# A change to a kernel

A Trainium2 kernel in Tile for eight cores. Each change is traced through the code before it is run; then its result is given, and at the end why.

## The inputs

From the reference program:

~~~python
D_MODEL = 1024
BATCH = 1
SEQ = 1024
DEPTH = 1
GRID_W = 64
CTX_LEN = 256
N_FOURIER_GROUPS = 4
FOURIER_GROUP_W = 128
FOURIER_W = N_FOURIER_GROUPS * FOURIER_GROUP_W
N_HEADS = 8
QK_NOPE = 64
QK_ROPE = 32
HEAD_QK = QK_NOPE + QK_ROPE
V_DIM = 64
Q_LORA = 256
KV_LORA = 128
MLA_W = N_HEADS * V_DIM
N_BRANCH = 2
D_FF = 4 * D_MODEL
D_IN = FOURIER_W + Q_LORA + KV_LORA + QK_ROPE + N_BRANCH * D_MODEL
ROPE_THETA = 10000.0
Q_BLOCK = 128
EPS = 1e-6
kernel_name = "hybrid_fourier_mla_dit_block"
_drawn_inputs = setup_float32
def setup_float32(seed: int = 0) -> dict:
    key = jax.random.key(0)
    ks = jax.random.split(key, 24)
    D, L = D_MODEL, DEPTH
    def w(k, shape, fan_in, mult=1.0):
        return jax.random.normal(k, shape, jnp.float32) * (mult * fan_in ** -0.5)
    def gain(k, shape):
        return 1.0 + 0.05 * jax.random.normal(k, shape, jnp.float32)
    return {
        "x": jax.random.normal(ks[0], (BATCH, SEQ, D), jnp.float32),
        "c": jax.random.normal(ks[1], (BATCH, D), jnp.float32),
        "ctx": jax.random.normal(ks[2], (BATCH, CTX_LEN, D), jnp.float32),
        "c_ctx": jax.random.normal(ks[3], (D,), jnp.float32),
        "ada_w": w(ks[4], (L, D, 6 * D), D, 0.5),
        "ada_b": 0.02 * jax.random.normal(ks[5], (L, 6 * D), jnp.float32),
        "norm1_g": gain(ks[6], (L, D)),
        "norm2_g": gain(ks[7], (L, D)),
        "w_in": w(ks[8], (L, D, D_IN), D),
        "b_gate": 0.02 * jax.random.normal(ks[9], (L, N_BRANCH * D), jnp.float32),
        "w_fourier": w(ks[10], (L, FOURIER_W, D), FOURIER_W),
        "q_norm_g": gain(ks[11], (L, Q_LORA)),
        "w_qb": w(ks[12], (L, Q_LORA, N_HEADS * HEAD_QK), Q_LORA),
        "kv_norm_g": gain(ks[13], (L, KV_LORA)),
        "w_kvb": w(ks[14], (L, KV_LORA, N_HEADS * (QK_NOPE + V_DIM)), KV_LORA),
        "q_gain": gain(ks[15], (L, HEAD_QK)),
        "k_gain": gain(ks[16], (L, HEAD_QK)),
        "w_mla_o": w(ks[17], (L, MLA_W, D), MLA_W),
        "w_out": w(ks[18], (L, D, D), D),
        "w_up": w(ks[19], (L, D, D_FF), D),
        "w_down": w(ks[20], (L, D_FF, D), D_FF),
    }
def setup_float32(seed=0):
    import zlib
    import numpy as np
    out = dict(_drawn_inputs(seed))
    spreads = {}
    factors = {'ctx': 8.0,
     'c_ctx': 6.662,
     'norm1_g': 7.972,
     'b_gate': 23.109,
     'q_norm_g': 8.0,
     'w_qb': 3.945,
     'kv_norm_g': 8.0,
     'q_gain': 8.0,
     'k_gain': 8.0,
     'norm2_g': 4.965}
    for name, (base, spread) in spreads.items():
        noise = np.random.default_rng([zlib.crc32(name.encode()), seed]).standard_normal(out[name].shape)
        drawn = base * np.exp(spread * noise) if base else spread * noise
        out[name] = __import__('jax').numpy.asarray(drawn.astype(out[name].dtype))
    for name, factor in factors.items():
        out[name] = (out[name] * factor).astype(out[name].dtype)
    return out
def setup_inputs():
    return {k: jnp.asarray(v).astype(jnp.bfloat16) for k, v in setup_float32(0).items()}
~~~

## The kernel

This version passes the check below. Parts that the changes do not touch are left out, as marked.

~~~python
import numpy as np
import ml_dtypes
import concourse.bass as bass
from concourse import mybir
BF = mybir.dt.bfloat16
F32 = mybir.dt.float32
F16 = mybir.dt.float16
ACTF = mybir.ActivationFunctionType
ALU = mybir.AluOpType
AX = mybir.AxisListType
CORES = ("core_a", "core_b", "hbm")
KB = 1024
def input_shard_spec():
    return {
        "x": (None, CORES, None),
        "ctx": (None, CORES, None),
        "c": (None, CORES),
        "c_ctx": (CORES,),
        "ada_w": (None, CORES, None),
        "w_qb": (None, None, CORES),
        "w_kvb": (None, None, CORES),
        "w_up": (None, None, CORES),
    }
def rope_tables():
    n = np.arange(1024)
    row, col = (n // 64).astype(np.float32), (n % 64).astype(np.float32)
    freqs = (10000.0 ** (-np.arange(8, dtype=np.float32) / 8)).astype(np.float32)
    ar, ac = row[:, None] * freqs[None], col[:, None] * freqs[None]
    ang = np.concatenate([ar, ar, ac, ac], axis=-1)
    return np.cos(ang).astype(np.float32), np.sin(ang).astype(np.float32)
def constants():
    cos, sin = rope_tables()
# ... lines 33 to 37 left out
    for i in range(32):
        if i < 16:
            xr[64 + i] = cos[rows, i]
            xr[96 + i] = sin[rows, i] * sgn[i]
        else:
            yc[64 + i] = cos[cols, i]
            yc[96 + i] = sin[cols, i] * sgn[i]
# ... lines 45 to 49 left out
    for p in range(8):
        for e in range(2):
            k = slice(128 * p + e, 128 * p + 128, 2)
            cs[p, :, 128 * e : 128 * e + 64] = cn[:512, k]
            cs[p, :, 128 * e + 64 : 128 * e + 128] = sn[:512, k]
# ... lines 55 to 64 left out
    cbh = np.concatenate([ident.astype(np.float16).view(np.uint16), cb.astype(ml_dtypes.bfloat16).view(np.uint16)], axis=1)
    return ktab, qtab, cs.astype(np.float16), cbh.view(ml_dtypes.bfloat16), ch.astype(np.float16)
def kernel(tc, ins, outs):
    nc = tc.nc
    ET = mybir.EngineType
    with tc.manual_schedule(engines={ET.PE, ET.Activation, ET.DVE}):
        _block(tc, nc, ins, outs)
def _block(tc, nc, ins, outs):
    G = [list(range(8))]
# ... lines 74 to 79 left out
    PE, ACT, DVE, POOL, SP = nc.tensor, nc.scalar, nc.vector, nc.gpsimd, nc.sync
    SYNC = mybir.DependencyInfo(mybir.DependencyClass.Sync, mybir.DependencyReason.DATA)
    MUL, ADD, SUB, MAX, MIN = ALU.mult, ALU.add, ALU.subtract, ALU.max, ALU.min
# ... lines 83 to 87 left out
    ):
        def at(shape, dt, name, kb):
            return arena.tile(shape, dt, name=name, offset=int(kb * KB))
        def ps(name, tag, dt=F32):
            bufs = {"s": 3, "t": 2, "f": 2, "v": 1}[tag]
            return psp.tile([128, 512 if dt == F32 else 1024], dt, name=name, tag=tag, bufs=bufs)
        w_g = [at([128, 8, 512], BF, f"w_g{i}", kb) for i, kb in enumerate([0, 8, 16, 80])]
        rsa = at([128, 1024], F32, "rsa", 24)
        g2r = at([128, 1024], F32, "g2r", 28)
# ... lines 97 to 110 left out
        junk1 = at([128, 1024], BF, "junk1", 100)
        snf = at([128, 512], F16, "snf", 102)
        CS = at([128, 4, 256], F16, "CS", 104)
        sd = [[at([128, 4, 256], F16, f"sd{h}{e}", 92 + 4 * h + 2 * e) for e in range(2)] for h in range(2)]
        ZT = at([128, 4, 256], F16, "ZT", 108)
        snk = at([128, 320], F16, "snk", 110)
# ... lines 117 to 122 left out
        U = [at([128, 512], F16, f"U{i}", 122 + i) for i in range(2)]
# ... lines 124 to 144 left out
        xk = at([128, 2560], BF, "xk", 167)
        gf = xf[:].bitcast(F16).rearrange("p (r f) -> p r f", r=8)
        gq = xq[:].bitcast(F16).rearrange("p (r f) -> p r f", r=8)
        gk = xk[:].bitcast(F16).rearrange("p (r f) -> p r f", r=8)
# ... lines 149 to 152 left out
        mp1a = shp.tile([128, 8, 32], F32, name="mp1a")
        mp2a = shp.tile([128, 8, 32], F32, name="mp2a")
        hla = shp.tile([64, 8, 128], BF, name="hla")
        gatt = shp.tile([128, 8, 64], F16, name="gatt")
        cbh = mp.tile([128, 384], BF, name="cbh")
        chh = mp.tile([128, 352], F16, name="chh")
        idh, ident, sel = cbh[:, 0:128].bitcast(F16), cbh[:, 128:256], cbh[:, 256:384]
        C128, nS128, comb = chh[:, 0:128], chh[:, 128:256], chh[:, 256:352]
        nident_t = mp.tile([128, 128], BF, name="nident")
        ones_t = mp.tile([128, 128], BF, name="ones")
        nident, ones = nident_t[:], ones_t[:]
        csil = mp.tile([128, 2], BF, name="csil")
        vecA = mp.tile([56, 128], BF, name="vecA")
        vecs = mp.tile([97, 128], BF, name="vecs")
        qtab = mp.tile([128, 80], F32, name="qtab")
        ktab = mp.tile([128, 64], F32, name="ktab")
        wq = mp.tile([128, 2, 128], BF, name="wq")
        wkv = mp.tile([128, 128], BF, name="wkv")
        loads = []
        def wload(out, in_, depth=3):
            d = SP.dma_start(out=out, in_=in_)
            if len(loads) >= depth:
                tc.add_manual_dep(d.ins, loads[-depth].ins.name, SYNC, reason="prefetch depth")
            loads.append(d)
            return d
        def rows(src):
            return src.rearrange("(r f) -> r f", f=128)
        def kpn(src):
            return src.rearrange("(k p) n -> p k n", p=128)
        SP.dma_start(out=csil[:, 0:1], in_=ins["c"][0].unsqueeze(1))
        ACT.dma_start(out=csil[:, 1:2], in_=ins["c_ctx"][:].unsqueeze(1))
        ACT.preload_act_table_set("natural_log_exp_and_others")
        wload(x_sb[:], ins["x"][0], depth=9)
        for i in range(2):
            wload(ada1[:, 1024 * i : 1024 * i + 1024], ins["ada_w"][0][:, 1024 * i : 1024 * i + 1024], depth=9)
        wload(ctx_sb[:], ins["ctx"][0], depth=9)
        SP.dma_start(out=cbh[:], in_=cbh_d[:, :])
        pid = SP.partition_id()
        eps = mp.tile([128, 4], F32, name="eps")
        bc32 = mp.tile([64, 128], BF, name="bc32")
# ... lines 193 to 199 left out
        ss1 = mp.tile([128, 2], F32, name="ss1")
        ss2 = mp.tile([128, 3], F32, name="ss2")
        st = mp.tile([128, 224], F16, name="st")
        sc = mp.tile([32, 224], F16, name="sc")
        kT = mp.tile([97, 1280], F16, name="kT")
        qT = mp.tile([97, 1024], F16, name="qT")
        V = mp.tile([128, 10, 65], BF, name="V")
# ... lines 207 to 217 left out
        ) as cc:
            sem = list(cc.sems)
            def gather(dst, src, s, pat="R p f -> S p R f"):
                inc = cc.remote_dma_broadcast_einops(dst, src, remote_sem=sem[s], repeat=pat)
                cc.wait_inc(sem[s], inc, acquire=[dst])
            POOL.dma_start(out=vecA[0:48, :], in_=rows(ins["ada_b"][0]))
            POOL.dma_start(out=vecA[48:56, :], in_=rows(ins["norm1_g"][0]))
            POOL.dma_start(out=vecs[83:84, 0:96], in_=ins["k_gain"][0:1, :])
            POOL.dma_start(out=vecs[82:83, :], in_=rows(ins["kv_norm_g"][0]))
            POOL.dma_start(out=vecs[80:82, :], in_=rows(ins["q_norm_g"][0]))
            POOL.dma_start(out=vecs[96:97, 0:96], in_=ins["q_gain"][0:1, :])
            POOL.dma_start(out=vecs[64:80, :], in_=rows(ins["b_gate"][0]))
            POOL.dma_start(out=vecs[0:8, :], in_=rows(ins["norm2_g"][0]))
            win = kpn(ins["w_in"][0])
            def load_qkv(i):
                return wload(w_qkv[:, 2 * i : 2 * i + 2, :], win[:, 2 * i : 2 * i + 2, 512:928], depth=9)
            for i in range(2):
                load_qkv(i)
            wu_d, wd_d = kpn(ins["w_up"][0]), kpn(ins["w_down"][0])
            ce = mp.tile([128, 2], F32, name="ce")
            csl = mp.tile([128, 2], F16, name="csl")
            ACT.activation(out=ce[:], in_=csil[:], func=ACTF.Exp, scale=-1.0)
            DVE.tensor_scalar(out=ce[:], in0=ce[:], scalar1=1.0, scalar2=None, op0=ADD)
            DVE.reciprocal(out=ce[:], in_=ce[:])
            DVE.tensor_tensor(out=csl[:], in0=ce[:], in1=csil[:], op=MUL)
            def warm_pe(n):
                warm = ps("warm", "s")
                for _ in range(n):
                    PE.matmul(warm[:], lhsT=x_sb[:, 0:128], rhs=x_sb[:, 0:512], start=True, stop=True)
            warm_pe(2)
            mps1 = ps("mps1", "f")
            for j in range(16):
                PE.matmul(mps1[:, 2 * j : 2 * j + 2], lhsT=ada1[:, 128 * j : 128 * j + 128], rhs=csl[:], start=True, stop=True)
            mp1 = mp.tile([128, 32], F32, name="mp1")
            mp1_w = DVE.tensor_copy(out=mp1[:], in_=mps1[:, 0:32])
            gather(mp1a[:], mp1[:], 0)
            def late_load(out, in_):
                d = POOL.dma_start(out=out, in_=in_)
                tc.add_manual_dep(d.ins, mp1_w.ins.name, SYNC, reason="gather first")
            for i in range(2, 4):
                d = load_qkv(i)
                tc.add_manual_dep(d.ins, mp1_w.ins.name, SYNC, reason="gather first")
            late_load(out=wkv[:], in_=ins["w_kvb"][0])
            late_load(out=wq[:, :, 0:96], in_=kpn(ins["w_qb"][0]))
            late_load(out=qtab[:], in_=qtab_d[:, :])
            late_load(out=chh[:], in_=chh_d[:, :])
            POOL.tensor_scalar(out=nident, in0=ident, scalar1=-1.0, scalar2=None, op0=MUL)
            for i in range(4):
                d = wload(w_f[:, 2 * i : 2 * i + 2, :], win[:, 2 * i : 2 * i + 2, 0:512])
                if i == 0:
                    tc.add_manual_dep(d.ins, mp1_w.ins.name, SYNC, reason="gather first")
            SP.dma_start(out=ktab[:], in_=ktab_d[bass.ds(pid * 128, 128), :])
            def load_g(c, i):
                return wload(w_g[c][:, 2 * i : 2 * i + 2, :], win[:, 2 * i : 2 * i + 2, 928 + 512 * c : 1440 + 512 * c], depth=4 if c > 1 else 3)
            for i in range(1):
                load_g(0, i)
            ssc = mp.tile([32, 1], F32, name="ssc")
            def rstd(out, bias, **kw):
                ACT.activation(out=out, in_=out, func=ACTF.Ln, bias=bias)
                ACT.activation(out=out, in_=out, func=ACTF.Exp, scale=-0.5)
            ACT.activation(out=junk1[:], in_=x_sb[:], func=ACTF.Square, scale=1.0 / 32.0, accum_out=ss1[:, 0:1])
            rstd(ss1[:, 0:1], eps[:, 0:1])
            ACT.activation(out=junk1[0:32, :], in_=ctx_sb[:], func=ACTF.Square, scale=1.0 / 32.0, accum_out=ssc[:])
            rstd(ssc[:], eps[0:32, 0:1])
            DVE.tensor_scalar(out=xn[:], in0=x_sb[:], scalar1=ss1[:, 0:1], scalar2=None, op0=MUL)
            ACT.activation(out=ctxn[:], in_=ctx_sb[:], func=ACTF.Copy, scale=ssc[:, 0:1])
            warm_pe(2)
            vTA = mp.tile([128, 56], F32, name="vTA")
            vpa = ps("vpa", "v", BF)
            PE.transpose(vpa[:, 0:56], vecA[:], ident[0:56, 0:56])
            DVE.tensor_copy(out=vTA[:], in_=vpa[:, 0:56])
            tps = [ps(f"tp_xn{i}", "t", F16) for i in range(2)]
            for k in range(8):
                PE.transpose(tps[k % 2][:, 128 * (k // 2) : 128 * (k // 2) + 128], xn[:, 128 * k : 128 * k + 128], idh)
            warm_pe(2)
            md1 = mp.tile([128, 32], F32, name="md1")
            DVE.tensor_reduce(out=md1[:], in_=mp1a[:].rearrange("p r j -> p j r"), axis=AX.X, op=ADD)
            m1v = md1[:].rearrange("p (j v) -> p j v", v=2)
            b1 = mp.tile([128, 8, 2], F32, name="b1")
            a1 = mp.tile([128, 8, 2], F32, name="a1")
            DVE.tensor_tensor(out=a1[:], in0=m1v[:, 8:16, :], in1=vTA[:, 8:16].unsqueeze(2).broadcast_to([128, 8, 2]), op=ADD)
            DVE.scalar_tensor_tensor(out=a1[:], in0=a1[:], scalar=1.0, in1=vTA[:, 48:56].unsqueeze(2).broadcast_to([128, 8, 2]), op0=ADD, op1=MUL)
            DVE.tensor_tensor(out=b1[:], in0=m1v[:, 0:8, :], in1=vTA[:, 0:8].unsqueeze(2).broadcast_to([128, 8, 2]), op=ADD)
            for k in range(8):
                src, dst = tps[k % 2][:, 128 * (k // 2) : 128 * (k // 2) + 128], hTs[k % 2][:, k // 2, :]
                if k % 2 == 0:
                    DVE.tensor_scalar(out=dst, in0=src, scalar1=a1[:, k, 0:1], scalar2=b1[:, k, 0:1], op0=MUL, op1=ADD)
                else:
                    ACT.activation(out=dst, in_=src, func=ACTF.Identity, scale=a1[:, k, 0:1], bias=b1[:, k, 0:1])
            tpcs = [ps(f"tp_cn{i}", "s", F16) for i in range(2)]
            pq = ps("pq", "s")
            def pq_mm(k):
                PE.matmul(pq[:, 0:416], lhsT=hTs[k % 2][:, k // 2, :], rhs=w_qkv[:, k, :], start=(k == 0), stop=(k == 7))
            for k in range(8):
                PE.transpose(tpcs[k % 2][:, 32 * (k // 2) : 32 * (k // 2) + 32], ctxn[:, 128 * k : 128 * k + 128], idh[0:32, 0:32])
            kgp = ps("kgp", "f")
            PE.matmul(kgp[:, 0:32], lhsT=sel[0:97, :], rhs=vecs[:, 64:96], start=True, stop=True)
            for k in range(8):
                pq_mm(k)
            for k in range(8):
                src, dst = tpcs[k % 2][:, 32 * (k // 2) : 32 * (k // 2) + 32], hcs[k % 2][:, k // 2, :]
                if k % 2 == 0:
                    DVE.tensor_scalar(out=dst, in0=src, scalar1=a1[:, k, 1:2], scalar2=b1[:, k, 1:2], op0=MUL, op1=ADD)
                else:
                    ACT.activation(out=dst, in_=src, func=ACTF.Identity, scale=a1[:, k, 1:2], bias=b1[:, k, 1:2])
            kgb = mp.tile([128, 64], F32, name="kgb")
            ktg = mp.tile([128, 64], F32, name="ktg")
# ... lines 325 to 335 left out
            vT = mp.tile([128, 97], F32, name="vT")
# ... lines 337 to 342 left out
            junk = mp.tile([128, 256], BF, name="junk")
# ... lines 344 to 348 left out
            krt = mp.tile([128, 2, 2, 8], F32, name="krt")
            kro = mp.tile([128, 32], F32, name="kro")
# ... lines 351 to 355 left out
            DVE.tensor_copy(out=st[:, 128:160], in_=pq[:, 384:416])
            DVE.tensor_tensor(out=st[:, 192:224], in0=kro[:], in1=krt[:].rearrange("p a h e -> p (a h e)"), op=ADD)
            DVE.tensor_copy(out=sc[:, 128:160], in_=pc[0:32, 128:160])
            DVE.tensor_tensor(out=sc[:, 192:224], in0=pc[0:32, 128:160], in1=kgb[0:32, 0:32], op=MUL)
            DVE.tensor_scalar(out=st[:, 0:128], in0=pq[:, 256:384], scalar1=ss2[:, 1:2], scalar2=None, op0=MUL)
            DVE.tensor_scalar(out=sc[:, 0:128], in0=pc[0:32, 0:128], scalar1=ss2[0:32, 2:3], scalar2=None, op0=MUL)
            warm_pe(4)
            qln = mp.tile([128, 256], F16, name="qln")
            ACT.activation(out=qln[:], in_=pq[:, 0:256], func=ACTF.Copy, scale=ss2[:, 0:1])
            tk = ps("tk", "t", F16)
            PE.transpose(tk[0:96, 160:288], st[:, 128:224], idh)
            PE.transpose(tk[0:96, 288:320], sc[:, 128:224], idh[0:32, 0:32])
            PE.transpose(tk[:, 0:128], st[:, 0:128], idh)
            PE.transpose(tk[:, 128:160], sc[:, 0:128], idh[0:32, 0:32])
            ACT.copy(out=snk[0:96, 160:320], in_=tk[0:96, 160:320])
            snk_w = DVE.tensor_scalar(out=snk[:, 0:160], in0=tk[:, 0:160], scalar1=vT[:, 82:83], scalar2=None, op0=MUL)
            gather(gk, snk[:], 1)
            tq = ps("tq", "v", F16)
            for k in range(2):
                PE.transpose(tq[:, 128 * k : 128 * k + 128], qln[:, 128 * k : 128 * k + 128], idh)
            for k in range(2):
                snq_w = DVE.tensor_scalar(out=snq[:, 128 * k : 128 * k + 128], in0=tq[:, 128 * k : 128 * k + 128], scalar1=vT[:, 80 + k : 81 + k], scalar2=None, op0=MUL)
            gather(gq, snq[:], 2)
            for kk in range(2):
                src = wq[:, kk, 64:96].rearrange(kv4, a=2, h=2)
                dst = wq[:, kk, 96:128].rearrange(kv4, a=2, h=2)
                DVE.tensor_copy(out=dst[:, :, 0, :], in_=src[:, :, 1, :])
                DVE.tensor_copy(out=dst[:, :, 1, :], in_=src[:, :, 0, :])
            DVE.tensor_tensor(out=vT[0:64, 96:97], in0=vT[0:64, 96:97], in1=vT[0:64, 83:84], op=MUL)
            qx = mp.tile([128, 16], F32, name="qx")
            qx_w = DVE.tensor_scalar(out=qx[:], in0=qtab[:, 0:16], scalar1=vT[:, 96:97], scalar2=1.0 / 16.0, op0=MUL, op1=MUL)
            for n in range(1, 8):
                d = load_g(n // 4, n % 4)
                if n < 5:
                    tc.add_manual_dep(d.ins, (qx_w if n > 1 else snk_w).ins.name, SYNC, reason="gather first")
            cs_v = cs_d[bass.ds(pid, 1)].rearrange("o (r p) f -> p (o r) f", p=128)
            wload(CS[:], cs_v, depth=4)
            for i in range(4):
                load_g(2, i)
            wf_d, wm_d, wo_d = kpn(ins["w_fourier"][0]), kpn(ins["w_mla_o"][0]), kpn(ins["w_out"][0])
            for i in range(4):
                wload(w_fo[:, i : i + 1, :], wf_d[:, i : i + 1, :], depth=4)
            for i in range(4):
                wload(ada2[:, 1024 * i : 1024 * i + 1024], ins["ada_w"][0][:, 2048 + 1024 * i : 3072 + 1024 * i], depth=4)
            for i in range(4):
                load_g(3, i)
            for i in range(4):
                wload(w_mo[:, i : i + 1, :], wm_d[:, i : i + 1, :], depth=4)
            for i in range(8):
                wload(w_out[:, i : i + 1, :], wo_d[:, i : i + 1, :], depth=4)
            pf = ps("pf", "f")
            for k in range(8):
                PE.matmul(pf[:, 0:512], lhsT=hTs[k % 2][:, k // 2, :], rhs=w_f[:, k, :], start=(k == 0), stop=(k == 7))
            ACT.copy(out=snf[:], in_=pf[:, 0:512])
            gather(gf, snf[:], 3)
            xT = mp.tile([128, 8, 128], BF, name="xT")
            tpx = ps("tp_x", "f", BF)
            for k in range(8):
                PE.transpose(tpx[:, 128 * k : 128 * k + 128], x_sb[:, 128 * k : 128 * k + 128], ident)
            warm_pe(1)
            nb = mp.tile([128, 16], F32, name="nb")
            gates = mp.tile([128, 16, 128], BF, name="gates")
            DVE.tensor_scalar(out=nb[:], in0=vT[:, 64:80], scalar1=-1.0, scalar2=None, op0=MUL)
            def gate_units(c, pg, o):
                def unit(j):
                    for k in range(8):
                        PE.matmul(
                            pg[:, o + 128 * j : o + 128 * j + 128],
                            lhsT=w_g[c][:, k, 128 * j : 128 * j + 128],
                            rhs=hTs[k % 2][:, k // 2, :],
                            start=(k == 0),
                            stop=(k == 7),
                        )
                return [lambda j=j: unit(j) for j in range(4)]
            def gate_copy(c, pg, o):
                DVE.tensor_copy(out=gt[c][:], in_=pg[:, o : o + 512].rearrange("p (j t) -> p j t", j=4))
            def gate_exp(c, js, src):
                for j in js:
                    ACT.activation(out=gt[c][:, j, :], in_=src(j), func=ACTF.Exp, scale=-1.0, bias=nb[:, 4 * c + j : 4 * c + j + 1])
            def gate_add(c):
                DVE.tensor_scalar(out=gt[c][:], in0=gt[c][:], scalar1=1e18, scalar2=1.0, op0=MIN, op1=ADD)
            def gate_ln(c):
                ACT.activation(out=gt[c][:], in_=gt[c][:], func=ACTF.Ln)
            def gate_sg(c):
                ACT.activation(out=gates[:, 4 * c : 4 * c + 4, :], in_=gt[c][:], func=ACTF.Exp, scale=-1.0)
            POOL.tensor_tensor(
                out=table[:],
                in0=qx[:].unsqueeze(2).broadcast_to([128, 16, 64]),
                in1=qtab[:, 16:80].unsqueeze(1).broadcast_to([128, 16, 64]),
                op=MUL,
            )
            tabf = table[:].rearrange("p a b -> p (a b)")
            kvc = mp.tile([128, 256], F16, name="kvc")
            def k_views(ch):
                if ch < 2:
                    r0 = 4 * ch
                    return 512, 4, gk[:, r0 : r0 + 4, 0:128], gk[64:96, r0 : r0 + 4, 160:288], gk[0:32, r0 : r0 + 4, 160:288]
                return 256, 8, gk[:, :, 128:160], gk[64:96, :, 288:320], gk[0:32, :, 288:320]
            kw, ks = [], []
            sqs = sqT + [mp.tile([128, 256], BF, name="sqT2")]
            lnk = lnT + [v1[0]]
            rsk = rsT + [v1[1]]
            sqq = [mp.tile([128, 512], BF, name="sqq0"), sqT[0]]
            def k_mm(ch):
                n, r, kvv, krr, krw = k_views(ch)
                w = ps(f"kw{ch}", "s")
                kw.append(w)
                PE.matmul(w[0:64, 0:n], lhsT=wkv[:, 0:64], rhs=kvv, start=True, stop=True)
                PE.matmul(w[64:96, 0:n], lhsT=idh[64:96, 64:96], rhs=krr, start=True, stop=True, tile_position=(64, 64))
                DVE.tensor_tensor(out=sqs[ch][64:96, 0:n].rearrange("p (r t) -> p r t", r=r), in0=krw, in1=krw, op=MUL)
                if ch == 0:
                    k_sq(0)
                elif ch == 1:
                    DVE.tensor_copy(out=sqs[1][0:64, 0:n], in_=w[0:64, 0:n])
                    DVE.tensor_tensor(out=sqs[1][0:64, 0:n], in0=sqs[1][0:64, 0:n], in1=sqs[1][0:64, 0:n], op=MUL)
            def k_sq(ch):
                n = k_views(ch)[0]
                ACT.activation(out=sqs[ch][0:64, 0:n], in_=kw[ch][0:64, 0:n], func=ACTF.Square)
            def k_ss(ch):
                n = k_views(ch)[0]
                ks.append(ps(f"ks{ch}", "t") if ch < 2 else kw[ch])
                o = 0 if ch < 2 else 256
                ks[ch] = ks[ch][0:96, o : o + n]
                PE.matmul(ks[ch], lhsT=ones[0:96, 0:96], rhs=sqs[ch][0:96, 0:n], start=True, stop=True)
            def k_ln(ch):
                n = k_views(ch)[0]
                ACT.activation(out=lnk[ch][0:96, 0:n], in_=ks[ch], func=ACTF.Ln, bias=eps[0:96, 1:2])
            def k_rs(ch):
                n = k_views(ch)[0]
                ACT.activation(out=rsk[ch][0:96, 0:n], in_=lnk[ch][0:96, 0:n], func=ACTF.Exp, scale=-0.5, bias=eps[0:96, 2:3])
            def k_fin(ch):
                n = k_views(ch)[0]
                DVE.tensor_tensor(out=kT[0:96, 512 * ch : 512 * ch + n], in0=kw[ch][0:96, 0:n], in1=rsk[ch][0:96, 0:n], op=MUL)
            def v_mm(h):
                pv_ = ps(f"pv_{h}", "v")
                for i in range(5):
                    kt = 5 * h + i
                    lhs = gk[:, kt, 0:128] if kt < 8 else kvc[:, 128 * (kt - 8) : 128 * (kt - 8) + 128]
                    PE.matmul(pv_[:, 64 * i : 64 * i + 64], lhsT=lhs, rhs=wkv[:, 64:128], start=True, stop=True)
                ACT.copy(out=V[:, 5 * h : 5 * h + 5, 0:64], in_=pv_[:, 0:320].rearrange("p (k d) -> p k d", k=5))
            qw, qs, pu = [], [], []
            def q_mm(ch):
                w = ps("qw0", "v") if ch == 0 else qw1t
                qw.append(w)
                for kk in range(2):
                    PE.matmul(w[:, 0:512], lhsT=wq[:, kk, :], rhs=gq[:, 4 * ch : 4 * ch + 4, 128 * kk : 128 * kk + 128], start=(kk == 0), stop=(kk == 1))
            def q_sq(ch):
                ACT.activation(out=sqq[ch][0:96, :], in_=qw[ch][0:96, 0:512], func=ACTF.Square)
            def q_ss(ch):
                qs.append(ps(f"qs{ch}", "t")[:])
                PE.matmul(qs[ch], lhsT=ones[0:96, :], rhs=sqq[ch][0:96, :], start=True, stop=True)
            def q_ln(ch):
                ACT.activation(out=lnQ[ch][:], in_=qs[ch], func=ACTF.Ln, bias=eps[:, 1:2])
            def q_rs(ch):
                ACT.activation(out=rsQ[ch][:], in_=lnQ[ch][:], func=ACTF.Exp, scale=-0.5, bias=eps[:, 3:4])
            def q_tab(ch):
                DVE.tensor_tensor(out=U[ch][:], in0=qw[ch][:, 0:512], in1=tabf[:, 512 * ch : 512 * ch + 512], op=MUL)
            def q_pu(ch):
                pu.append(ps(f"pu{ch}", "ts"[ch]))
                PE.matmul(pu[ch][0:96, :], lhsT=comb, rhs=U[ch][:], start=True, stop=True)
            def q_fin(ch):
                DVE.tensor_tensor(out=qT[0:96, 512 * ch : 512 * ch + 512], in0=pu[ch][0:96, :], in1=rsQ[ch][0:96, :], op=MUL)
            fy = mp.tile([128, 4, 128], F16, name="fy")
            mf = mp.tile([128, 8, 128], BF, name="mf")
            for h in range(2):
                for e in range(2):
                    f = slice(256 * h, 256 * h + 256)
                    POOL.tensor_tensor(out=sd[h][e][:], in0=gf[:, 0:4, f], in1=gf[:, 4:8, f], op=SUB if e else ADD)
            def dft_unit(pz, h, g):
                for e in range(2):
                    o = 256 * g + 128 * e
                    for r in range(4):
                        PE.matmul(pz[:, o : o + 128], lhsT=sd[h][e][:, r, 128 * g : 128 * g + 128], rhs=CS[:, r, 128 * e : 128 * e + 128], start=(r == 0), stop=(r == 3))
            def dft_out(pz, h):
                DVE.tensor_copy(out=ZT[:, 2 * h : 2 * h + 2, :], in_=pz[:].rearrange("p (g t) -> p g t", g=2))
            def dft2(tag):
                py = ps("py", tag)
                for g in range(4):
                    z = ZT[:, g, :].rearrange("p (e c m) -> p e c m", e=2, c=2)
                    PE.matmul(py[:, 128 * g : 128 * g + 128], lhsT=C128, rhs=z[:, :, 0, :], start=True, stop=False)
                    PE.matmul(py[:, 128 * g : 128 * g + 128], lhsT=nS128, rhs=z[:, :, 1, :], start=False, stop=True)
                return py
            def dft2_out(py):
                ACT.activation(out=fy[:].rearrange("p g (m e) -> p g e m", e=2), in_=py[:, 0:512].rearrange("p (g e m) -> p g e m", g=4, e=2), func=ACTF.Copy, scale=float((1024 * 128) ** -0.5))
            DVE.tensor_copy(out=kvc[:].rearrange("p (r t) -> p r t", r=8), in_=gk[:, :, 128:160])
            qw1t = ps("qw1", "f")
            pg0 = ps("pg0", "f")
            g0u = gate_units(0, pg0, 0)
            k_mm(0)
            k_mm(1)
            k_ss(0)
            k_ln(0)
            k_rs(0)
            k_mm(2)
            DVE.tensor_copy(out=xT[:], in_=tpx[:].rearrange("p (k t) -> p k t", k=8))
            q_mm(0)
            q_sq(0)
            q_mm(1)
            k_fin(0)
            q_tab(0)
            q_ss(0)
            q_ln(0)
            q_rs(0)
            g0u[0]()
            q_pu(0)
            q_tab(1)
            g0u[1]()
            k_ss(1)
            k_ln(1)
            k_rs(1)
            k_sq(2)
            q_fin(0)
            g0u[2]()
            atts = mp.tile([128, 8, 64], F16, name="atts")
            mx, mb, pvs = {}, {}, {}
            def sc_ctx(pair):
                c = ps(f"scx{pair}", "s")
                m = mx[pair]
                for i in range(2):
                    qt = 2 * pair + i
                    PE.matmul(c[:, 256 * i : 256 * i + 256], lhsT=qT[0:96, 128 * qt : 128 * qt + 128], rhs=kT[0:96, 1024:1280], start=True, stop=True)
                DVE.tensor_reduce(out=m[:, :, 2], in_=c[:].rearrange("p (i k) -> p i k", i=2), axis=AX.X, op=MAX)
            def sc_x(pair, i, h):
                qt = 2 * pair + i
                t = ps(f"sc{qt}_{h}", {(1, 0): "v", (1, 1): "t"}.get((qt, h), "s"))
                PE.matmul(t[:], lhsT=qT[0:96, 128 * qt : 128 * qt + 128], rhs=kT[0:96, 512 * h : 512 * h + 512], start=True, stop=True)
                DVE.tensor_reduce(out=mx[pair][:, i, h : h + 1], in_=t[:], axis=AX.X, op=MAX)
            def sc_max(pair):
                b = mb[pair] = mp.tile([128, 2], BF, name=f"mb{pair}", tag="mb", bufs=2)
                DVE.tensor_reduce(out=b[:], in_=mx[pair][:], axis=AX.X, op=MAX)
            def sc_part(pair, n):
                if n == 0:
                    mx[pair] = mp.tile([128, 2, 3], F32, name=f"mx{pair}", tag="mx", bufs=2)
                if n == 4:
                    sc_ctx(pair)
                    sc_max(pair)
                else:
                    sc_x(pair, n % 2, n // 2)
            def maxrow(pair):
                pr = ps(f"pr{pair}", "s")
                for i in range(2):
                    PE.matmul(pr[96:97, 128 * i : 128 * i + 128], lhsT=mb[pair][:, i : i + 1], rhs=nident, start=True, stop=True)
                ACT.copy(out=qT[96:97, 256 * pair : 256 * pair + 256], in_=pr[96:97, 0:256])
            def st_exp(n):
                pair, kk = n // 5, n % 5
                t = ps(f"st{pair}_{kk}", "t")
                for i in range(2):
                    kt = 2 * kk + i
                    PE.matmul(t[:, 256 * i : 256 * i + 256], lhsT=kT[0:97, 128 * kt : 128 * kt + 128], rhs=qT[0:97, 256 * pair : 256 * pair + 256], start=True, stop=True)
                ACT.activation(out=Pb[n % 4][:], in_=t[:], func=ACTF.Exp)
# ... lines 606 to 619 left out
            def normalise(pair):
                pvc = mp.tile([128, 2, 65], F32, name=f"pvc{pair}", tag="pvc", bufs=2)
                ACT.copy(out=pvc[:], in_=pvs[pair][:, 0:130].rearrange("p (j d) -> p j d", j=2))
                rec = mp.tile([128, 2], F32, name=f"rec{pair}", tag="rec", bufs=2)
                DVE.reciprocal(out=rec[:], in_=pvc[:, :, 64])
                bank["att"] = DVE.tensor_tensor(out=atts[:, 2 * pair : 2 * pair + 2, :], in0=pvc[:, :, 0:64], in1=rec[:].unsqueeze(2).broadcast_to([128, 2, 64]), op=MUL)
            mp2 = mp.tile([128, 32], F32, name="mp2")
            bank = {}
            def mod2_mm():
                bank["m2"] = ps("mps2", "f")
                for j in range(32):
                    PE.matmul(bank["m2"][:, j : j + 1], lhsT=ada2[:, 128 * j : 128 * j + 128], rhs=csl[:, 0:1], start=True, stop=True)
            def mod2_out():
                DVE.tensor_copy(out=mp2[:], in_=bank["m2"][:, 0:32])
                gather(mp2a[:], mp2[:], 4)
            def g_unit(c, j):
                if j % 2 == 0:
                    bank[c, j // 2] = ps(f"pg{c}_{j // 2}", "t" if (c, j) == (1, 0) else "f")
                for k in range(8):
                    PE.matmul(
                        bank[c, j // 2][:, 128 * (j % 2) : 128 * (j % 2) + 128],
                        lhsT=w_g[c][:, k, 128 * j : 128 * j + 128],
                        rhs=hTs[k % 2][:, k // 2, :],
                        start=(k == 0),
                        stop=(k == 7),
                    )
            def g_exp(c, h):
                gate_exp(c, (2 * h, 2 * h + 1), lambda j: bank[c, h][:, 128 * (j % 2) : 128 * (j % 2) + 128])
            def z_unit(h, g):
                if g == 0:
                    bank["z", h] = ps(f"pz{h}", "f")
                dft_unit(bank["z", h], h, g)
            def py_unit():
                bank["y"] = dft2("f")
            def pfo_unit(h, half):
                if half == 0:
                    bank["fo", h] = ps(f"pfo{h}", "s")
                for j in (2 * half, 2 * half + 1):
                    for g in range(4):
                        PE.matmul(bank["fo", h][:, 128 * j : 128 * j + 128], lhsT=w_fo[:, g, 512 * h + 128 * j : 512 * h + 128 * j + 128], rhs=fy[:, g, :], start=(g == 0), stop=(g == 3))
            def mf_out(h):
                DVE.tensor_tensor(out=mf[:, 4 * h : 4 * h + 4, :], in0=bank["fo", h][:].rearrange("p (j t) -> p j t", j=4), in1=gates[:, 4 * h : 4 * h + 4, :], op=MUL)
            def g_fill(c):
                f = [(lambda j=j: g_unit(c, j), [lambda j=j: g_exp(c, j // 2)] if j % 2 and c < 3 else []) for j in range(4)]
                f[3] = f[3] + ({1: [None, lambda: gate_add(c), lambda: gate_ln(c), lambda: gate_sg(c)], 2: [None, lambda: gate_add(c)], 3: []}[c],)
                return f
            def z_fill(h):
                return [(lambda: z_unit(h, 0), []), (lambda: z_unit(h, 1), [lambda: dft_out(bank["z", h], h)])]
            fill = g_fill(1) + z_fill(0) + z_fill(1)
            fill += [(mod2_mm, [mod2_out])] + g_fill(2)[0:2] + [(py_unit, [lambda: dft2_out(bank["y"])])] + g_fill(2)[2:4]
# ... lines 670 to 672 left out
            def fill_drain():
                while drains:
                    drains.pop(0)()
            def fill_pe(n):
                for _ in range(n):
                    fill_drain()
                    if fill:
                        f, d, *p = fill.pop(0)
                        f()
                        drains.extend(d)
                        if p:
                            posts.extend(p[0])
            def fill_post():
                if posts:
                    p = posts.pop(0)
                    if p is not None:
                        p()
            def g0_exp(*js):
                gate_exp(0, js, lambda j: pg0[:, 128 * j : 128 * j + 128])
# ... lines 692 to 725 left out
            def pv_step(n):
                pv_mm(n)
                if n % 5 == 4:
                    normalise(n // 5)
            def ga_posts():
                g_exp(3, 0)
                g_exp(3, 1)
                gate_ln(2)
                gate_sg(2)
            for n in range(20):
                if n == 14:
                    md2 = mp.tile([128, 32], F32, name="md2")
                    DVE.tensor_reduce(out=md2[:], in_=mp2a[:].rearrange("p r j -> p j r"), axis=AX.X, op=ADD)
                    DVE.tensor_tensor(out=md2[:], in0=md2[:], in1=vTA[:, 16:48], op=ADD)
                    g1, b2, g2 = md2[:, 0:8], md2[:, 8:16], md2[:, 24:32]
                    a2 = mp.tile([128, 8], F32, name="a2")
                    DVE.scalar_tensor_tensor(out=a2[:], in0=md2[:, 16:24], scalar=1.0, in1=vT[:, 0:8], op0=ADD, op1=MUL)
                    b2h = mp.tile([128, 8], BF, name="b2h")
                    DVE.tensor_copy(out=b2h[:], in_=b2)
# ... lines 745 to 762 left out
            ga_posts()
            inc = cc.remote_dma_broadcast_einops(gatt[:], atts[:], remote_sem=sem[5], rearrange="R p S f -> S p R f")
            cc.wait_inc(sem[5], inc, acquire=[gatt[:]])
            assert not (fill or posts or drains)
            for i in range(4):
                wload(w_up[:, 2 * i : 2 * i + 2, :], wu_d[:, 2 * i : 2 * i + 2, :], depth=4)
            def load_dn(n):
                q, i = n // 8, n % 8
                return wload(w_dn[q][:, 4 * i : 4 * i + 4, :], wd_d[:, 4 * i : 4 * i + 4, 256 * q : 256 * q + 256])
            for n in range(9):
                d = load_dn(n)
                if 5 <= n < 8:
                    tc.add_manual_dep(d.ins, bank["att"].ins.name, SYNC, reason="exchange first")
# ... lines 776 to 796 left out
            bu = mp.tile([128, 4], F32, name="bu")
            DVE.tensor_copy(out=bu[:], in_=bup[:, 0:4])
            for h in range(4):
                pao = ps(f"pao{h}", "tf"[h // 2])
                sl = slice(2 * h, 2 * h + 2)
                for j in (2 * h, 2 * h + 1):
                    for g in range(4):
                        PE.matmul(pao[:, 128 * (j % 2) : 128 * (j % 2) + 128], lhsT=w_mo[:, g, 128 * j : 128 * j + 128], rhs=attT[:, g, :], start=(g == 0), stop=(g == 3))
                DVE.tensor_tensor(out=ya[:, sl, :], in0=pao[:, 0:256].rearrange("p (j t) -> p j t", j=2), in1=gates[:, 8 + 2 * h : 10 + 2 * h, :], op=MUL)
                DVE.tensor_tensor(out=yT[:, sl, :], in0=ya[:, sl, :], in1=mf[:, sl, :], op=ADD)
            pxt = [ps(f"px{i}", "sssv"[i]) for i in range(4)]
            def wo_mm(j, k):
                PE.matmul(
                    pxt[j // 2][:, 128 * (j % 2) : 128 * (j % 2) + 128],
                    lhsT=w_out[:, k, 128 * j : 128 * j + 128],
                    rhs=yT[:, k, :],
                    start=(k == 0 and j % 2 == 0),
                    stop=(k == 7 and j % 2 == 1),
                    skip_group_check=True,
                )
# ... lines 817 to 819 left out
            for jp in range(4):
                for k in range(0 if jp > 1 else 4, 8):
                    for j in (2 * jp, 2 * jp + 1):
                        wo_mm(j, k)
                for j in (2 * jp, 2 * jp + 1):
                    DVE.scalar_tensor_tensor(out=x2T[:, j, :], in0=pxt[jp][:, 128 * (j % 2) : 128 * (j % 2) + 128], scalar=g1[:, j : j + 1], in1=xT[:, j, :], op0=MUL, op1=ADD)
                    xa = ACT.activation(out=x2a[:, j, :], in_=x2T[:, j, :], func=ACTF.Copy, scale=a2[:, j : j + 1])
                    if j < 2:
                        gather(xh[j], x2a[:, j, :], 12 + j)
                if jp:
                    gather(xh[1 + jp], x2a[:, 2 * jp : 2 * jp + 2, :].rearrange("p j t -> p (j t)"), 13 + jp)
            for n in range(9, 12):
                d = load_dn(n)
                tc.add_manual_dep(d.ins, xa.ins.name, SYNC, reason="gathers first")
            for jp in range(4):
                ACT.activation(out=x2s[:, 2 * jp : 2 * jp + 2, :], in_=x2T[:, 2 * jp : 2 * jp + 2, :], func=ACTF.Square)
            def up_mm(t, f, h, k):
                v = xh[k] if k < 2 else xh[1 + k // 2]
                o = 0 if k < 2 else 128 * (k % 2)
                PE.matmul(t[:], lhsT=w_up[:, k, 128 * f : 128 * f + 128], rhs=v[:, 4 * h : 4 * h + 4, o : o + 128], start=(k == 0), stop=(k == 7))
            def up_out(n, t, f, h):
                rt, rl = rts[n % 2], rls[n % 2]
                rl3 = rl[:].rearrange("p (r t) -> p r t", r=4)
                dst = uS[max(f - 1, 0)][:, 4 * h : 4 * h + 4, 128 * (f == 1) : 128 * (f == 1) + 128]
                DVE.tensor_tensor(out=rt[:], in0=t[:], in1=rsa[:, 512 * h : 512 * h + 512], op=MUL)
                ACT.activation(out=rl[:], in_=rt[:], func=ACTF.Relu, bias=bu[:, f : f + 1])
                return lambda: DVE.tensor_tensor(out=dst, in0=rl3, in1=rl3, op=MUL)
            def u_send(i):
                inc = cc.remote_dma_broadcast_einops(uv[i], uS[i][:], remote_sem=sem[18 + i], rearrange="R p S f -> S p R f")
                cc.wait_inc(sem[18 + i], inc, acquire=[uv[i]])
            grp = [(f, h) for f in range(2) for h in range(2)]
            pup = [ps(f"pup{i}", "ttfs"[i]) for i in range(4)]
            for k in range(8):
# ... lines 853 to 859 left out
                if k == 1:
                    DVE.tensor_copy(out=x2r[:], in_=x2p[:])
                    x2q = mp.tile([128, 128], BF, name="x2q")
                    with nc.allow_low_precision("same rounding as the squares"):
                        DVE.tensor_reduce(out=x2q[:], in_=x2s[:].rearrange("p j t -> p t j"), axis=AX.X, op=ADD)
                if k == 3:
                    pss = ps("pss", "s")
# ... lines 867 to 869 left out
                    hl = mp.tile([64, 128], BF, name="hl")
                    DVE.tensor_copy(out=hl[:], in_=rs2[0:64, :])
                    rw = DVE.tensor_tensor(out=hl[32:64, :], in0=rs2[32:64, :], in1=hl[32:64, :], op=SUB)
                    gather(hla[:], hl[:], 17)
                if k == 6:
                    for h in range(2):
# ... lines 876 to 878 left out
            for n in range(12, 32):
                d = load_dn(n)
                if n < 15:
                    tc.add_manual_dep(d.ins, rw.ins.name, SYNC, reason="gather first")
# ... lines 883 to 901 left out
            def u_chunk(k):
                r, i = k // 4, k % 4
                return uv[max(i - 1, 0)][:, r, 128 * (i == 1) : 128 * (i == 1) + 128]
            kparts = [[4 * r + i for r in range(8) for i in p] for p in ((0, 1), (2,), (3,))]
            def down(t, q, part, lo=0, n=256):
                kp = range(32) if part is None else kparts[part]
                for a, k in enumerate(kp):
                    PE.matmul(
                        t[:, 0:n],
                        lhsT=u_chunk(k),
                        rhs=w_dn[q][:, k, lo : lo + n],
                        start=(not part and a == 0),
                        stop=(part in (None, 2) and a == len(kp) - 1),
                    )
            def emit(i, t, q, lo=0, n=256):
                c = 256 * q + lo
                tm, os_ = tms[i % 2], oss[q][:, lo : lo + n]
                DVE.tensor_tensor(out=tm[:, 0:n], in0=t[:, 0:n], in1=g2r[:, c : c + n], op=MUL)
                d = DVE.tensor_tensor(out=os_, in0=tm[:, 0:n], in1=x2r[:, c : c + n], op=ADD)
                gather(og[q][:, :, lo : lo + n], os_, 6 + i)
                return d
            def store(q):
                return SP.dma_start(out=out_v[:, :, 256 * q : 256 * q + 256], in_=og[q])
            pd = [ps("pd0", "t"), ps("pd1", "t")]
            for q, part in [(0, 0), (0, 1), (1, 0), (0, 2), (1, 1), (1, 2)]:
# ... lines 927 to 930 left out
            for q in (2, 3):
                for h in range(2):
                    t = ps(f"pd{q}{h}", "s")
                    lo, n = ((0, 128), (128, 128))[h] if q == 2 else ((0, 192), (192, 64))[h]
                    down(t, q, None, lo, n)
                    ow = emit(2 * q - 2 + h, t, q, lo, n)
            d = store(2)
            tc.add_manual_dep(d.ins, ow.ins.name, SYNC, reason="exchange first")
            store(3)
~~~

## The check

Each version is built for the chip and then run in the instruction-level simulator with its race detector on. The run must end, and the outputs must be finite and agree with the reference within bounds. A version can fail by a data race, a semaphore race, a deadlock, NaN or inf, wrong values, a read of memory that it has not written, or a refusal by the build. The simulator fills memory that was never written with NaN and refuses most reads of bytes that still belong to an earlier tile. Tile gives a tile its slot at its first write; tiles of one tag take their slots in the order in which the code first writes them, while other ready work may be reordered; a deadlock over slots is found when the kernel is built.

## Change 1, to the kernel above

~~~diff
--- before.py
+++ after.py
@@ -268,7 +268,7 @@
                     tc.add_manual_dep(d.ins, mp1_w.ins.name, SYNC, reason="gather first")
             SP.dma_start(out=ktab[:], in_=ktab_d[bass.ds(pid * 128, 128), :])
             def load_g(c, i):
-                return wload(w_g[c][:, 2 * i : 2 * i + 2, :], win[:, 2 * i : 2 * i + 2, 928 + 512 * c : 1440 + 512 * c], depth=4 if c > 1 else 3)
+                return wload(w_g[c][:, 2 * i : 2 * i + 2, :], win[:, 2 * i : 2 * i + 2, 928 + 512 * c : 1440 + 512 * c], depth=(3, 5, 4, 4)[c])
             for i in range(1):
                 load_g(0, i)
             ssc = mp.tile([32, 1], F32, name="ssc")
@@ -407,7 +407,6 @@
             for k in range(8):
                 PE.matmul(pf[:, 0:512], lhsT=hTs[k % 2][:, k // 2, :], rhs=w_f[:, k, :], start=(k == 0), stop=(k == 7))
             ACT.copy(out=snf[:], in_=pf[:, 0:512])
-            gather(gf, snf[:], 3)
             xT = mp.tile([128, 8, 128], BF, name="xT")
             tpx = ps("tp_x", "f", BF)
             for k in range(8):
@@ -517,10 +516,6 @@
                 DVE.tensor_tensor(out=qT[0:96, 512 * ch : 512 * ch + 512], in0=pu[ch][0:96, :], in1=rsQ[ch][0:96, :], op=MUL)
             fy = mp.tile([128, 4, 128], F16, name="fy")
             mf = mp.tile([128, 8, 128], BF, name="mf")
-            for h in range(2):
-                for e in range(2):
-                    f = slice(256 * h, 256 * h + 256)
-                    POOL.tensor_tensor(out=sd[h][e][:], in0=gf[:, 0:4, f], in1=gf[:, 4:8, f], op=SUB if e else ADD)
             def dft_unit(pz, h, g):
                 for e in range(2):
                     o = 256 * g + 128 * e
@@ -547,7 +542,13 @@
             k_ln(0)
             k_rs(0)
             k_mm(2)
-            DVE.tensor_copy(out=xT[:], in_=tpx[:].rearrange("p (k t) -> p k t", k=8))
+            xT_w = DVE.tensor_copy(out=xT[:], in_=tpx[:].rearrange("p (k t) -> p k t", k=8))
+            gather(gf, snf[:], 3)
+            tc.add_manual_dep(cc.last_trigger.ins, xT_w.ins.name, SYNC, reason="gate weights first")
+            for h in range(2):
+                for e in range(2):
+                    f = slice(256 * h, 256 * h + 256)
+                    POOL.tensor_tensor(out=sd[h][e][:], in0=gf[:, 0:4, f], in1=gf[:, 4:8, f], op=SUB if e else ADD)
             q_mm(0)
             q_sq(0)
             q_mm(1)
~~~

### Trace

1. The diff, in order.
- Hunk 1: `load_g` depth becomes `(3, 5, 4, 4)[c]`. It touches the SP loads into `w_g[c]` and the `loads` list.
- Hunk 2: removes `gather(gf, snf[:], 3)` after the `snf` copy (sem[3], `snf`, `gf` on `xf`).
- Hunk 3: removes four POOL `sd[h][e]` operations.
- Hunk 4: names the `xT` copy `xT_w`, then puts the gather, a manual dependency from `cc.last_trigger` on `xT_w`, and the four POOL operations there, after `k_mm(2)` and before `q_mm(0)`.

2. Depths. The old values were c=0:3, 1:3, 2:4, 3:4, so only c=1 moves, from 3 to 5. For n=4 the list ends w_f3, g00, g01, g02, g03, so `loads[-5]` is w_f3. For n=7 it ends g02, g03, g10, g11, g12, so it is g02. The next load, `CS` at depth 4, looks back to g10. Every target is an earlier entry on the same SP queue, so no cycle can arise. For n=4 the `qx_w` edge stays, since `n < 5`.

3. Could five loads in flight mix their completions? The Trainium skill on DMA warns that two DMAs sharing one semaphore can satisfy a wait early. The manual edge only throttles; each matmul on `w_g[1]` carries its own dependency on the tile write, and `x_sb` and others already run at depth 9. The `w_g[1]` bytes, 8 to 16 KiB, are unchanged, and reuse of earlier tiles there is tracked by access, not by depth.

4. Is `snf` intact when the later gather reads it? `ACT.copy(out=snf[:], in_=pf[:, 0:512])` writes 512 fp16, 1 KiB at 102 to 103. Printed neighbours: `junk1` 100 to 102, `CS` 104 to 106, `sd` 92 to 100, `U` 122 to 124. The code now between copy and gather writes `xT`, `nb`, `table`, `kvc`, `sqs`, `lnk[0]`, `rsk[0]`, PSUM. Some of those arena offsets are left out, so their disjointness is not shown; no printed line lands on 102 to 103.

5. Does a reader of `gf` or `sd` now come first? The gather is placed ahead of all four POOL operations, and `wait_inc(..., acquire=[dst])` precedes them. The readers of `sd` are `dft_unit` calls inside `z_unit`, reached only through `fill`, which is consumed after `q_fin(0)`. Nothing between the old and new place (`k_mm`, `k_ss`, `k_ln`, `k_rs`) names `gf` or `sd`. POOL reads SBUF fp16 and writes SBUF fp16 in both forms, with shapes [128,4,256] on each side.

6. Can the trigger wait for `xT_w` in a circle? `xT_w` reads `tpx`, written by eight PE transposes of `x_sb`. Ahead of it on DVE stand the `kvc` copy, the `k_mm(0)` square, and the `k_mm(1)` and `k_mm(2)` parts. They need `gk` (sem[1]), `wkv` and PE, never `gf`. On PE ahead: the `pf` matmuls and `k_mm`, none needing `gf`; `k_ss(0)` and ACT `k_ln(0)` likewise.

7. Does POOL, perhaps blocked at the trigger, hold back something `xT_w` needs? The earlier POOL item is `table`, needed by `q_tab(0)`, which follows `xT_w` on DVE. The `gk` and `gq` gathers precede in code, and an edge on `xT_w` means the `gf` trigger can be placed only after `xT_w`, hence after the `gk` wait that `xT_w` follows. No cycle there. The `gf` exchange needs all eight cores to reach `xT_w`; each does so from gathers 0 and 1, so none waits on another's `gf`.

8. PSUM tag "f", two buffers: first writes run kgp, …, `pf`, `tpx`, then `qw1`, `pg0`. `qw1` at `q_mm(1)` takes the slot that the `snf` copy frees; `pg0` at `g0u[0]` takes the slot `xT_w` frees. Neither release depends on the gather, because the gather reads SBUF `snf`.

9. Semaphores: sem[3] still has one broadcast and one wait. Gather 4 comes later through `mod2_out` in `fill`, and its index is its own. Code order of gathers stays 0, 1, 2, 3, 4.

10. The new name `cc.last_trigger` is a builder attribute defined in no printed line; it is used right after the only new broadcast, and `wait_inc` intervenes. Whether it yields that broadcast's trigger is unseen. An edge onto any earlier trigger could circle through `gk`, but the name does not suggest that.

11. Weighing: the depth change only throttles, the moved block keeps producer before consumer, and the new edge points backwards in time. The riskiest new access is the delayed gather of `snf` into `gf`, closed by its position before the four POOL reads and its wait with `acquire`. The forecast is that the version passes, with residual doubt on hidden arena offsets and `last_trigger`.

Verdict before the run: it passes the check (chance of passing: 84 in 100).

### Result

The version passed the check.

## Why change 1 passed

A near version read memory that it had not written, or went out of bounds:

~~~text
concourse.bass_interp.WorkerFailure: Worker process crashed during simulation: 2 (exit code 1), 3 (exit code 1), 4 (exit code 1), 5 (exit code 1), 6 (exit code 1), 7 (exit code 1)
Worker 2 raised RuntimeError: Attempt to read data for sbuf tensor xf_186 (id: 84) accessed memory that's uninitialized
(The other workers' errors are in this exception's `raised`, and on stderr.)
~~~

From that version to this one:

~~~diff
--- before.py
+++ after.py
@@ -517,8 +517,4 @@
             fy = mp.tile([128, 4, 128], F16, name="fy")
             mf = mp.tile([128, 8, 128], BF, name="mf")
-            for h in range(2):
-                for e in range(2):
-                    f = slice(256 * h, 256 * h + 256)
-                    POOL.tensor_tensor(out=sd[h][e][:], in0=gf[:, 0:4, f], in1=gf[:, 4:8, f], op=SUB if e else ADD)
             def dft_unit(pz, h, g):
                 for e in range(2):
@@ -550,4 +546,8 @@
             gather(gf, snf[:], 3)
             tc.add_manual_dep(cc.last_trigger.ins, xT_w.ins.name, SYNC, reason="gate weights first")
+            for h in range(2):
+                for e in range(2):
+                    f = slice(256 * h, 256 * h + 256)
+                    POOL.tensor_tensor(out=sd[h][e][:], in0=gf[:, 0:4, f], in1=gf[:, 4:8, f], op=SUB if e else ADD)
             q_mm(0)
             q_sq(0)
~~~

The easiest place to break was the order between the arrival of `gf` and its readers. `gf` is a float16 view of `xf`, which the peers' pushes fill. `cc.wait_inc(sem[s], inc, acquire=[dst])` executes nothing by itself; it makes this core's later accesses of the acquired buffer wait for the count, not its earlier ones. That rule is a fact of the tools, not of a skill page. For a `gf` reader written before the `gather` call, nothing therefore makes it wait for the pushes.

The near version shows this. It moved `gather(gf, snf[:], 3)` below `k_mm(2)` but left the four `POOL.tensor_tensor(out=sd[h][e][:], in0=gf[:, 0:4, f], in1=gf[:, 4:8, f], ...)` operations above it. Worker 2 reported a read of `xf_186` that was "uninitialized". The four `POOL` reads of `gf`, a view of `xf`, are the only lines that differ between the two versions, so the failing read is one of theirs.

The passing version puts these operations directly after the gather, so the acquire covers them. The added edge on `xT_w` cannot close a circle: the DVE and PE work ahead of `xT_w` needs `gk`, never `gf`. `sd` is still written before `dft_unit`, whose calls come later through `fill`. How the near version would behave on a chip is not run.

The trace in hindsight. Step 5 decided it: the gather with its acquire stands ahead of the four POOL reads. That is the order the near version lacked.

Step 8 is false in "first writes run kgp": `mps1` is the first tile of tag "f". Its slot conclusion stands.

Step 10 is false in "An edge onto any earlier trigger could circle through `gk`": the trigger of gather 2 feeds `gq`, whose printed readers, the `q_mm` matmuls, follow what `xT_w` needs, so that edge would not circle.

The depth counts of step 2 recount correctly. Step 4 rested on left-out offsets and step 10 on a guess about `cc.last_trigger`. The pass settles both doubts for this check only.

To carry over. When a gather is moved later in a kernel, check that every read of what it delivers is also written after the `cc.wait_inc` with that `acquire`, since the wait holds only later accesses; then check that the edge added to its trigger needs nothing the gather delivers.
